# A change to a kernel

A Trainium2 kernel in raw Bass. Each change is traced through the code before it is run; then its result is given, and at the end why.

## The inputs

From the reference program:

~~~python
D_MODEL = 1024
BATCH = 1
SEQ = 512
DEPTH = 2
DEC_BATCH = 8
DEC_SEQ = 1
PAST_LEN = 256
PAGE_SIZE = 128
N_A = DEPTH // 2
N_B = DEPTH - N_A
HEAD_DIM = 64
N_HEADS = D_MODEL // (2 * HEAD_DIM)
QK_DIM = N_HEADS * 2 * HEAD_DIM
V_DIM = N_HEADS * 2 * HEAD_DIM
D_FF = ((8 * D_MODEL // 3 + 255) // 256) * 256
CONV_WIDTH = 31
ROPE_THETA = 10000.0
Q_BLOCK = 128
EPS = 1e-6
LAMBDA_STD = 0.1
kernel_name = "yoco_conformer_diffattn_step"
_drawn_inputs = setup_inputs
def setup_inputs(seed: int = 0) -> dict:
    key = jax.random.key(seed)
    ks = jax.random.split(key, 32)
    n_pages = PAST_LEN // PAGE_SIZE
    n_pool = (DEC_BATCH * n_pages * 5) // 4
    f32 = jnp.float32
    nrm = lambda k, shape, s: jax.random.normal(k, shape, f32) * s
    gain = lambda k, shape: 1.0 + 0.02 * jax.random.normal(k, shape, f32)
    page_table = jax.random.permutation(ks[5], n_pool)[:DEC_BATCH * n_pages]
    page_table = page_table.reshape(DEC_BATCH, n_pages).astype(jnp.int32)
    return {
        "x_prompt": nrm(ks[0], (BATCH, SEQ, D_MODEL), 1.0),
        "x_sample": nrm(ks[1], (DEC_BATCH, DEC_SEQ, D_MODEL), 1.0),
        "state_conv": nrm(ks[2], (N_A, DEC_BATCH, CONV_WIDTH - 1, D_MODEL), 0.5),
        "cache_k": nrm(ks[3], (n_pool, PAGE_SIZE, N_HEADS, 2 * HEAD_DIM), 1.0),
        "cache_v": nrm(ks[4], (n_pool, PAGE_SIZE, N_HEADS, 2 * HEAD_DIM), 1.0),
        "page_table": page_table,
        "norm_ffn": gain(ks[6], (DEPTH, 2, D_MODEL)),
        "ffn_w_in": nrm(ks[7], (DEPTH, 2, D_MODEL, 2 * D_FF), D_MODEL ** -0.5),
        "ffn_w_out": nrm(ks[8], (DEPTH, 2, D_FF, D_MODEL), D_FF ** -0.5),
        "norm_mix": gain(ks[9], (DEPTH, D_MODEL)),
        "conv_w_in": nrm(ks[10], (N_A, D_MODEL, 2 * D_MODEL), D_MODEL ** -0.5),
        "conv_b_in": nrm(ks[11], (N_A, 2 * D_MODEL), 0.02),
        "conv_dw": nrm(ks[12], (N_A, CONV_WIDTH, D_MODEL), CONV_WIDTH ** -0.5),
        "conv_dw_b": nrm(ks[13], (N_A, D_MODEL), 0.02),
        "conv_ln_g": gain(ks[14], (N_A, D_MODEL)),
        "conv_ln_b": nrm(ks[15], (N_A, D_MODEL), 0.02),
        "conv_w_out": nrm(ks[16], (N_A, D_MODEL, D_MODEL), D_MODEL ** -0.5),
        "conv_b_out": nrm(ks[17], (N_A, D_MODEL), 0.02),
        "kv_norm": gain(ks[18], (D_MODEL,)),
        "w_kv": nrm(ks[19], (D_MODEL, QK_DIM + V_DIM), D_MODEL ** -0.5),
        "w_q": nrm(ks[20], (N_B, D_MODEL, QK_DIM), D_MODEL ** -0.5),
        "lambda_q1": nrm(ks[21], (N_B, HEAD_DIM), LAMBDA_STD),
        "lambda_k1": nrm(ks[22], (N_B, HEAD_DIM), LAMBDA_STD),
        "lambda_q2": nrm(ks[23], (N_B, HEAD_DIM), LAMBDA_STD),
        "lambda_k2": nrm(ks[24], (N_B, HEAD_DIM), LAMBDA_STD),
        "subln_g": gain(ks[25], (N_B, 2 * HEAD_DIM)),
        "w_o": nrm(ks[26], (N_B, V_DIM, D_MODEL), V_DIM ** -0.5),
        "norm_final": gain(ks[27], (D_MODEL,)),
    }
def setup_inputs(seed=0):
    import zlib
    import numpy as np
    out = dict(_drawn_inputs(seed))
    spreads = {}
    factors = {'norm_ffn': 3.76,
     'norm_mix': 2.667,
     'conv_b_in': 2.754,
     'conv_ln_g': 3.259,
     'conv_ln_b': 2.867,
     'kv_norm': 2.906,
     'lambda_q1': 4.077,
     'lambda_k1': 6.874,
     'subln_g': 41.346,
     'norm_final': 9.702,
     'conv_b_out': 5.392}
    for name, (base, spread) in spreads.items():
        noise = np.random.default_rng([zlib.crc32(name.encode()), seed]).standard_normal(out[name].shape)
        drawn = base * np.exp(spread * noise) if base else spread * noise
        out[name] = __import__('jax').numpy.asarray(drawn.astype(out[name].dtype))
    for name, factor in factors.items():
        out[name] = (out[name] * factor).astype(out[name].dtype)
    return out
~~~

## The kernel

This version passes the check below. Parts that the changes do not touch are left out, as marked.

~~~python
import math
from contextlib import ExitStack
import numpy as np
import concourse.bass as bass
from concourse import mybir
from concourse.alu_op_type import AluOpType as ALU
F32 = mybir.dt.float32
F32R = mybir.dt.float32r
BF16 = mybir.dt.bfloat16
I32 = mybir.dt.int32
ACT = mybir.ActivationFunctionType
AX = mybir.AxisListType
P = 128
D = 1024
KD = D // P
SEQ = 512
NS = 8
T = SEQ + NS
HALF = T // 2
FF = 2816
KF = FF // P
HEADS = 8
HD = 64
CW = 31
PAST = 256
PAGE = 128
NPG = PAST // PAGE
NPOOL = NS * NPG * 5 // 4
EPS = 1e-6
SCALE = HD ** -0.5
LAM_INIT = 0.8 - 0.6 * math.exp(-0.3 * 1)
KW = KF // 2
MIX = KF - KD
NEG = -1.0e30
VEC = {}
# ... lines 36 to 40 left out
NVEC = _at
C_ID, C_ROT, C_MASK, C_PAIR, C_EVEN, C_ODD = 0, P, 2 * P, 3 * P, 3 * P + HD, 3 * P + HD + 1
NCST = C_ODD + 1
DVE_TAPS, PE_TAPS, ACT_TAPS = 18, 6, 7
# ... lines 45 to 50 stand in the diff
        self.groups = chunks // 4
        self.chunk0 = self.unit0 = self.pair0 = self.h0 = self.set = self.next = None
def plan(w_in, w_out, c_in, c_out, w_kv, w_q, w_o):
    def pair(w, half):
        v = w.rearrange("(k p) (a m c) -> a p m k c", p=P, a=2, c=P)
        return lambda g, c: v[(c % 2) ^ half, :, 2 * g + c // 2, :, :]
# ... lines 57 to 68 left out
    chunk = unit = pairs = h = sets = 0
# ... lines 70 to 83 left out
def trunk(nc, xT, vec_d, cst_d, rope_d, lam_d, stateT, state, cache_k, cache_v, pages, w_in, w_out, c_in, c_out,
          w_kv, w_q, w_o, y_d, conv_d, new_state_d, k_d, v_d, vs_d):
    q_dram = nc.dram_tensor("q_dram", (HEADS, NS * P), F32, kind="Internal").ap()
    phases = plan(w_in, w_out, c_in, c_out, w_kv, w_q, w_o)
    KIND = {}
# ... lines 89 to 91 left out
    with ExitStack() as ctx:
        def sb(name, shape, dt=F32):
            return ctx.enter_context(nc.sbuf_tensor(name, shape, dt))
        def sem(name):
            return ctx.enter_context(nc.semaphore(name))
        cursor = [-(-nc.sbuf_base // 32) * 32]
        top = cursor[0]
        def place(name, shape, dt=F32, at=None):
            size = int(np.prod(shape[1:])) * (2 if dt == BF16 else 4)
            if at is None:
                at = cursor[0]
# ... lines 103 to 121 left out
        cst = place("cst", [P, NCST])
# ... lines 123 to 144 left out
        junk, = (place("junk", [P, P], at=where["vec"][0] + VEC["dw"] * 4),)
        XG, HH, HL = where["xg_hi"][0], where["h_hi"][0], where["h_lo"][0]
        room = MIX * T * 4
        def over(base, size, items):
            made, at = [], base
            for name, shape in items:
                made.append(place(name, shape, at=at))
                at = where[name][1]
            assert at <= base + size, (items, at - base - size)
            return made
        lam_row, lam_prod = over(HH, room, [("lam_row", [1, 4, HD]), ("lam_prod", [1, 2, HD])])
        conv, made_0 = over(HL, room, [("conv", [P, KD, T]), ("made_0", [P, ACT_TAPS - 1, SEQ])])
        glu, conv_b, tail, diag, made_1 = over(HH, room, [
            ("glu", [P, 2, CW - 1 + T]), ("conv_b", [P, SEQ]), ("tail", [P, KD, CW - 1 + NS]), ("diag", [P, 2, PE_TAPS, P]),
            ("made_1", [P, ACT_TAPS, SEQ])])
        STATE_TILES = 4
        past, = over(HH + (KF - STATE_TILES) * T * 4, STATE_TILES * T * 4, [("past", [P, KD, CW - 1, NS])])
# ... lines 162 to 168 stand in the diff
        cs_q, kprod = over(HL + KF * T * 4 - late, late, [("cs_q", [P, 2, T]), ("kprod", [P, NPG * BATCH, P])])
# ... lines 170 to 179 stand in the diff
        ps_rot = ps_all[:, 6:8, 0:HALF]
        q_bank = ps_all[:, 5:6, 0:HALF].broadcast_to([P, 2, HALF])
        def halves(ap):
            return ap.rearrange("p (a b) -> p a b", a=2)
# ... lines 184 to 226 left out
        dve_self = sem("dve_self")
        in_kt, in_vt = sem("in_kt"), sem("in_vt")
        vec_in = sem("vec_in")
        x_in = [sem(f"x_in{i}") for i in range(4)]
# ... lines 231 to 236 stand in the diff
        scores_done = sem("scores_done")
        max_done = sem("max_done")
        exp_done = sem("exp_done")
        a_done = sem("a_done")
        aT_done = sem("aT_done")
        aT_copied = sem("aT_copied")
        o_done = sem("o_done")
        o_taken, o_var, o_inv, o_normed, o_turned = sem("o_taken"), sem("o_var"), sem("o_inv"), sem("o_normed"), sem("o_turned")
        o_hi_made = sem("o_hi_made")
        o_lo_made = sem("o_lo_made")
        kprod_done = sem("kprod_done")
        kred_done = sem("kred_done")
        d_new, d_scores, d_max, d_exp, d_weights = (sem(n) for n in ("d_new", "d_scores", "d_max", "d_exp", "d_weights"))
        d_turned, d_turned_read, d_out, d_squared, d_stat, d_normed = (
            sem(n) for n in ("d_turned", "d_turned_read", "d_out", "d_squared", "d_stat", "d_normed"))
# ... lines 252 to 269 left out
        def groups(engine, ph, body, first=False, last=False):
# ... lines 271 to 292 left out
        def col(name, i):
            at = VEC[name] + i
            return vec[:, at:at + 1] if isinstance(at, int) else vec[:, bass.ds(at, 1)]
        def at(tensor, m):
# ... lines 297 to 305 left out
        EARLY = 5
        LN_DIRECT = 5
        ln_sq = [t_out[:, 0, :], t_out[:, 1, :], t_act[:, 1, :]]
        Q0 = KIND["q"][0].unit0
# ... lines 310 to 318 stand in the diff
        def diagonal(m, i):
            return diag[:, (m + i // PE_TAPS) % 2 if isinstance(m, int) else m, i % PE_TAPS, :]
        products = [[made_0[:, i, :] for i in range(ACT_TAPS - 1)] + [sq[:, 0, 0:SEQ]],
                    [made_1[:, i, :] for i in range(ACT_TAPS)]]
# ... lines 323 to 325 left out
        def _(sp):
            def load_chunk(ph, g, c):
                n = ph.chunk0 + 4 * g + c
                if not (isinstance(n, int) and n < 4):
                    wait_then_address(sp, weights_ready, n - 3)
                dst = raw[:, c, 0:ph.tiles * P].rearrange("p (k c) -> p k c", c=P)
                sp.dma_start(dst, ph.weights(g, c)).then_inc(raw_full[c], 16)
            def load_k(i, page_ids):
                h, j = divmod(i, 2)
                if i >= 2:
                    sp.wait_ge(kprod_done, i - 1)
                for g in range(NPG):
                    for b in range(BATCH):
                        pg = page_ids[NPG * (BATCH * j + b) + g]
# ... lines 340 to 348 stand in the diff
                sp.dma_start(qb[:, :, :].rearrange("p b f -> p (b f)"), q_dram[h:h + 1, :].broadcast_to([P, NS * P])
                             ).then_inc(qb_full, 16)
            def load_v(n, i, page_ids):
                if n:
                    sp.wait_ge(v_page_used, i // NPG + 1)
                strip = cache_v[bass.ds(page_ids[i], 1), :, n * SEQ:(n + 1) * SEQ].rearrange("a t f -> (a t) f")
                sp.dma_start(v_pages[:, i, :], strip).then_inc(v_page_full[i], 16)
            def queries(ph):
# ... lines 357 to 361 left out
                sp.wait_ge(chunk_used, ph.chunk0)
                page_ids = [sp.value_load(pages_s[0:1, i:i + 1], min_val=0, max_val=NPOOL - 1) for i in range(NS * NPG)]
# ... lines 364 to 367 left out
                for h in range(HEADS):
                    pass_q(h)
                    if h == 6:
                        sp.wait_ge(chunk_used, ph.chunk0 + ph.chunks)
# ... lines 372 to 385 left out
            sp.dma_start(vec[:, :], vec_d).then_inc(vec_in, 16)
            for i in range(len(x_in)):
                k = slice(i * KD // len(x_in), (i + 1) * KD // len(x_in))
                if i < 2:
                    half = slice(i * KD // 2, (i + 1) * KD // 2)
                    dst = raw[:, 0, i * KD // 2 * P:(i + 1) * KD // 2 * P].rearrange("p (k c) -> p k c", c=P)
                    sp.dma_start(dst, first_chunk.weights(0, 0)[:, half, :]).then_inc(raw_full[0] if i else first_half, 16)
                sp.dma_start(x[:, k, :], xT[:, k, :]).then_inc(x_in[i], 16)
            load_chunk(first_chunk, 0, 1)
            sp.dma_start(cst[:, :], cst_d).then_inc(inputs, 16)
            sp.dma_start(lam_row[0:1, :, :], lam_d).then_inc(inputs, 16)
            sp.dma_start(pages_s[0:1, :], pages).then_inc(inputs, 16)
            load_chunk(first_chunk, 0, 2)
            load_chunk(first_chunk, 0, 3)
            sp.dma_start(past[:, :, :, :], stateT).then_inc(in_state, 16)
# ... lines 401 to 412 left out
            sp.wait_ge(kv_out, N_KV_OUT)
            sp.wait_ge(out_done, N_OUT)
        @block.tensor
        def _(pe):
            def chunk(ph, g, c, between=(), tiles=None, halves=(0, 1), to=None):
                n = ph.chunk0 + 4 * g + c
                u = ph.unit0 + (4 * g + c if ph.per == 1 else 2 * g + c // 2)
                part = c % ph.per
                slot = c % 2 if ph.per == 1 else c // 2
                tiles = tiles or range(ph.tiles)
                very_first = isinstance(n, int) and n == 0
                if very_first:
                    pe.wait_ge(first_lo, 1)
                else:
                    pe.wait_ge(weights_ready, n + 1)
                if part == 0 and not (isinstance(u, int) and u < 2):
                    pe.wait_ge(drained, u - 1)
                opening = isinstance(g, int) and g == 0 and (c < ph.per or ph.kind == "conv_out" and c == 1) and ph.kind != "v"
                last_v = ph.kind == "v" and g == ph.groups - 1 and c == 3
                for k in tiles:
                    if very_first and k == KD // 2:
                        pe.wait_ge(weights_ready, 1)
                    if k in between:
                        between[k]()
                    kk = part * ph.tiles + k
                    if ph.kind == "down":
                        hi, lo, need = h_hi[:, kk], h_lo[:, kk], (h_ready, ph.h0 - KF + kk + 1)
                    elif ph.kind == "conv_out":
                        hi, lo, need = h_hi[:, MIX + kk], h_lo[:, MIX + kk], (h_ready, ph.h0 - KD + kk + 1)
                    elif ph.kind == "o":
                        hi, lo, need = h_hi[:, MIX + kk], h_lo[:, MIX + kk], (o_lo_made, HEADS + halves[-1])
                    else:
                        hi, lo, need = xg_hi[:, kk], xg_lo[:, kk], (xg_ready, KD * ph.set + kk + 1)
                    if opening:
                        pe.wait_ge(*need)
                    for i, (w, m) in enumerate(((w_hi, hi), (w_hi, lo), (w_lo, hi))):
                        for s in halves:
                            mm = nc.tensor.matmul(to[:, s, :] if to else unit[slot][:, s, :], w[:, c % 2, k * P:(k + 1) * P],
                                                  m[:, s * HALF:(s + 1) * HALF], start=kk == 0 and i == 0,
                                                  stop=kk == ph.per * ph.tiles - 1 and i == 2)
                    if last_v and k < KD - 1:
                        mm.then_inc(xg_free, 1)
                if tiles[-1] == ph.tiles - 1:
                    if halves[-1] == 1:
                        mm.then_inc(chunk_used, 1)
                    elif ph.kind == "q":
                        mm.then_inc(half_done, 1)
            def mean(m, src, out):
                for s in range(2):
                    mm = nc.tensor.matmul(out[:, s, :], ones_d[:, :], src[:, s * HALF:(s + 1) * HALF],
                                          start=m == 0, stop=m == KD - 1)
                return mm
            def tap_products(m):
# ... lines 466 to 469 left out
                for i in range(n):
                    if i % PE_TAPS == 0:
                        pe.wait_ge(diag_made, PE_TAPS * m + min(i + PE_TAPS, n))
                    mm = nc.tensor.matmul(ps_all[:, 4 + m % 2, :], diagonal(m, i), glu[:, m % 2, v + i:v + i + SEQ],
                                          start=i == 0, stop=i == n - 1)
                mm.then_inc(pe_tapped, 1)
# ... lines 476 to 480 left out
            def layer_norm(made):
                tap_products(KD - 1)
                for m in range(KD - 3, KD):
                    mm = conv_mean(m)
                mm.then_inc(mean_done, 1)
# ... lines 486 to 491 left out
            def variance(sums, free):
# ... lines 493 to 497 left out
                for s in range(2):
                    mm = nc.tensor.matmul(ps_stat[:, s, :], ones_d[:, :], acc[:, s * HALF:(s + 1) * HALF], start=True, stop=True)
                mm.then_inc(var_done, 1)
# ... lines 501 to 506 left out
            def turn_v(m):
# ... lines 508 to 512 left out
                for t in range(SEQ // P):
                    mm = nc.tensor.transpose(ps_all[:, 6, t * P:(t + 1) * P], t_gate[:, m % 2, t * P:(t + 1) * P],
                                             cst[:, C_ID:C_ID + P])
                mm.then_inc(v_turned, 1)
            def scores(s):
                h, t = divmod(s, SEQ // P)
                keys = (t + 1) * P
                if t == 0:
                    pe.wait_ge(rope_done, KD + h + 1)
                if s >= 2:
                    pe.wait_ge(exp_done, s - 1)
                else:
                    pe.wait_ge(drained, Q0 + s + 1)
                for c in range(2):
                    rows = slice(c * HD, (c + 1) * HD)
                    nc.tensor.matmul(ps_all[:, 2 * (s % 2) + c, 0:keys], q_slots[rows, h % Q_SLOTS, t * P:(t + 1) * P],
                                     kT[rows, h, 0:keys], start=True, stop=False)
                for c in range(2):
                    mm = nc.tensor.matmul(ps_all[:, 2 * (s % 2) + c, keys - P:keys], ident_b[:, :], mask_b[:, :],
                                          start=False, stop=True)
                mm.then_inc(scores_done, 1)
            def turn_a(s):
# ... lines 535 to 540 stand in the diff
                mm.then_inc(aT_done, 1)
            def values(s):
                h, t = divmod(s, SEQ // P)
                pe.wait_ge(aT_copied, s + 1)
                if s:
                    pe.wait_ge(o_taken, s)
                for k in range(t + 1):
                    mm = nc.tensor.matmul(ps_all[:, 6, t * P:(t + 1) * P], aT[s % 2][:, k, :],
                                          vT[:, k, h * P:(h + 1) * P], start=k == 0, stop=k == t)
                mm.then_inc(o_done, 1)
            def turn_o(h):
                pe.wait_ge(o_normed, h + 1)
                if h:
                    pe.wait_ge(o_lo_made, h)
# ... lines 555 to 560 stand in the diff
                if i == 0:
                    pe.wait_ge(drained, Q0 + m)
                if i == 2:
                    pe.wait_ge(half_drained, k + 1)
                half = KD // 2
                chunk(ph, m // 4, m % 4, tiles=range(i % 2 * half, (i % 2 + 1) * half), halves=(i // 2,), to=q_bank)
            def sample_scores(n):
                rows, mine = slice(n * HD, (n + 1) * HD), slice(n * BATCH, (n + 1) * BATCH)
                pe.wait_ge(d_new, 1 + 2 * (n + 1))
                pe.wait_ge(o_lo_made, (SCORES_AT[n] - 8) // 4 + 1)
                pe.wait_ge(kred_done, HEADS * (n + 1))
                for g in range(NPG):
                    nc.tensor.matmul(ps_all[rows, 7, g * P:(g + 1) * P], s_dec[:, g, mine].rearrange("p h j -> p (h j)"),
                                     cst[:, C_ID:C_ID + P], start=True, stop=True)
                nc.tensor.matmul(ps_all[rows, 7, PAST:PAST + 1], z_dec[:, mine].rearrange("p h b c -> p (h b c)"),
                                 ones_d[:, 0:1], start=True, stop=True).then_inc(d_scores, 1)
# ... lines 577 to 582 stand in the diff
                nc.tensor.matmul(ps_all[:, 7, 2 * HD:2 * HD + half], p_dec[rows, PAST:PAST + 1].broadcast_to([HD, P]),
                                 cst[rows, C_PAIR + n * half:C_PAIR + (n + 1) * half], start=True, stop=True).then_inc(d_turned, 1)
            def sample_values(n, b):
                pe.wait_ge(d_turned_read, n + 1)
                if n == 0 and b == 0:
# ... lines 588 to 598 stand in the diff
                chunk(q, 0, 0, {EARLY: lambda: variance(sums, (rstd_made, made))})
# ... lines 600 to 606 stand in the diff
                    if s < 4 * (KD - Q_FIRST):
# ... lines 608 to 613 stand in the diff
                            pe.wait_ge(drained, Q0 + Q_FIRST)
                        values(s - 1)
                    h, t = divmod(s - 7, 4)
                    if t == 0 and 0 <= h < HEADS:
# ... lines 618 to 623 stand in the diff
                    if s in TURN_AT:
                        turn_samples(TURN_AT.index(s))
# ... lines 626 to 632 stand in the diff
                o = KIND["o"][0]
                chunk(o, 0, 0, tiles=range(KD // 2), halves=(0,))
                pe.wait_ge(d_inv, 2)
                nc.tensor.matmul(ps_all[:, 4, 0:HD], inv[0:HD, 0:1].broadcast_to([HD, P]), cst[0:HD, C_ID:C_ID + HD],
                                 start=True, stop=True).then_inc(d_spread, 1)
                chunk(o, 0, 0, tiles=range(KD // 2, KD), halves=(0,))
                chunk(o, 0, 1, halves=(0,))
            sums = 0
            made = 0
            for ph in phases:
                if fresh(ph):
                    sums += KD
                def ramp():
                    half = KD // 2
                    chunk(ph, 0, 0, tiles=range(half))
                    for k in range(half):
                        chunk(ph, 0, 1, tiles=range(k, k + 1))
# ... lines 650 to 693 left out
        def _(act):
            def round_hi(ph, g, c):
# ... lines 696 to 700 left out
                nc.scalar.activation(w_hi[:, c % 2, 0:w], raw[:, c, 0:w], ACT.Copy).then_inc(hi_made, 1)
            def ahead(ph, g, c):
                to = coming(ph, g, c)
                if to:
                    round_hi(*to)
            def x_hi(s, m):
                nc.scalar.activation(xg_hi[:, m, :], x[:, m, :], ACT.Copy, scale=gain(s, m)).then_inc(xg_hi_made, 1)
# ... lines 708 to 718 left out
            half = KD // 2 * P
# ... lines 720 to 723 left out
            nc.scalar.activation(w_hi[:, 0, 0:half], raw[:, 0, 0:half], ACT.Copy).then_inc(first_hi, 1)
            for m in range(KD):
# ... lines 726 to 728 left out
                if m == 1:
                    act.wait_ge(raw_full[0], 16)
                    nc.scalar.activation(w_hi[:, 0, half:2 * half], raw[:, 0, half:2 * half], ACT.Copy).then_inc(hi_made, 1)
# ... lines 732 to 739 left out
            nc.scalar.activation(ident_b[:, :], cst[:, C_ID:C_ID + P], ACT.Copy).then_inc(mask_made, 1)
            nc.scalar.activation(mask_b[:, :], cst[:, C_MASK:C_MASK + P], ACT.Copy).then_inc(mask_made, 1)
# ... lines 742 to 744 left out
            def up(ph):
                def body(g):
                    for q in range(2):
# ... lines 748 to 759 left out
                        nc.scalar.activation(at(h_hi, 2 * g + q), t_out[:, q, :], ACT.Copy).then_inc(h_hi_made, 1)
                groups(act, ph, body, first=True, last=True)
            def residual(ph):
                key = (ph.kind, ph.j)
                sums = SUMS_BEFORE[key]
                def body(g):
                    for c in range(4):
# ... lines 767 to 770 left out
                        if c % ph.per == ph.per - 1:
# ... lines 772 to 774 left out
                            if final:
                                nc.scalar.activation(sq[:, slot, :], at(x, m), ACT.Square).then_inc(squared, 1)
# ... lines 777 to 781 left out
                            else:
                                nc.scalar.activation(sq[:, slot, :], at(x, m), ACT.Square).then_inc(squared, 1)
                groups(act, ph, body, last=True)
            def conv_in(ph):
# ... lines 786 to 823 left out
                for m in range(KD):
# ... lines 825 to 827 left out
                    to = sq[:, m % 2, :] if m < LN_DIRECT else ln_sq[m - LN_DIRECT]
                    nc.scalar.activation(to, conv[:, m, :], ACT.Square).then_inc(squared, 1)
                act.dma_start(conv_d, tail[:, :, :]).then_inc(out_done, 16)
                root()
                for m in range(KD):
# ... lines 833 to 836 left out
                    nc.scalar.activation(h_hi[:, MIX + m, :], t_act[:, m % 2, :], ACT.Copy).then_inc(h_hi_made, 1)
            def swap(r, u):
                act.wait_ge(drained, u + 1)
                for b in range(4):
                    to, of = b * (HD // 2), (b ^ 1) * (HD // 2)
                    act.dma_start(t_out[to:to + HD // 2, r % 2, :], t_gate[of:of + HD // 2, r % 2, :]).then_inc(swapped[r % 2], 16)
# ... lines 843 to 854 left out
            def store_v(m):
                act.wait_ge(v_turned, m + 1)
                nc.scalar.activation(v_tok[:, m, :], ps_all[:, 6, :], ACT.Copy).then_inc(v_copied, 1)
# ... lines 858 to 876 left out
            def attention():
                def exps(s):
# ... lines 879 to 882 left out
                    for c in range(2):
                        e = nc.scalar.activation(pr[:, s % 2, c, 0:keys], ps_all[:, 2 * (s % 2) + c, 0:keys], ACT.Exp,
                                                 bias=nmx[:, s % 2, c:c + 1],
                                                 accum_out=lsum[:, s // 4 % 2, s % 4, c:c + 1])
                    e.then_inc(exp_done, 1)
# ... lines 888 to 895 stand in the diff
                    if s + 1 < STEPS:
                        exps(s + 1)
                    if s < STEPS:
                        keys = (s % 4 + 1) * P
# ... lines 900 to 905 stand in the diff
                        act.wait_ge(d_max, n + 1)
                        nc.scalar.activation(p_dec[rows, :], ps_all[rows, 7, 0:PAST + 1], ACT.Exp, bias=mx_s[rows, 1:2],
                                             accum_out=mx_s[rows, 2:3]).then_inc(d_exp, 1)
                    if 1 <= s <= STEPS:
                        h, t = divmod(s - 1, 4)
                        act.wait_ge(o_done, s)
                        o_t = ps_all[:, 6, t * P:(t + 1) * P]
                        nc.scalar.activation(junk[:, :], o_t, ACT.Square, accum_out=ssq[:, h % 2, t:t + 1])
                        nc.scalar.activation(o_raw[h % 2][:, t, :], o_t, ACT.Copy).then_inc(o_taken, 1)
# ... lines 915 to 918 left out
                    if t == 0 and 0 <= h < HEADS:
                        if h >= HEADS // 2:
                            act.wait_ge(kprod_done, 2 * HEADS - 1 if h == HEADS // 2 else 2 * HEADS)
# ... lines 922 to 924 left out
                act.wait_ge(d_out, 1)
                nc.scalar.activation(dec_sq[:, :], dec_o[:, :], ACT.Square).then_inc(d_squared, 1)
                act.wait_ge(d_normed, 1)
                nc.scalar.activation(h_hi[:, MIX:KF, SEQ:T], dec_n[:, :].rearrange("p (h b) -> p h b", h=HEADS),
                                     ACT.Copy, scale=sub_g[:, 0:1]).then_inc(o_hi_made, 1)
# ... lines 930 to 949 left out
        def _(dve):
# ... lines 951 to 962 left out
            def ahead(ph, g, c):
                to = coming(ph, g, c)
# ... lines 965 to 970 left out
            def rms():
# ... lines 972 to 979 left out
                nc.vector.scalar_tensor_tensor(rstd[:, :], acc[:, :], 1.5, rstd[:, :], ALU.add, ALU.mult).then_inc(rstd_made, 1)
# ... lines 981 to 984 left out
            def first_sum(m):
# ... lines 986 to 988 left out
                nc.vector.tensor_tensor(acc[:, :], acc[:, :], sq[:, m % 2, :], ALU.add).then_inc(summed, 2 if m == 1 else 1)
            half = KD // 2 * P
            dve.wait_ge(first_hi, 1)
            nc.vector.tensor_tensor(w_lo[:, 0, 0:half], raw[:, 0, 0:half], w_hi[:, 0, 0:half], ALU.subtract).then_inc(first_lo, 1)
# ... lines 993 to 1008 left out
            nc.vector.tensor_reduce(lam_s[0:1, 0:2], lam_prod[0:1, :, :], AX.X, ALU.add).then_inc(lam_step, 1)
# ... lines 1010 to 1019 left out
            def up(ph):
# ... lines 1021 to 1032 left out
                def past_taps(g):
# ... lines 1034 to 1036 left out
                    nc.vector.tensor_tensor(weighed[:, :, :], past[:, bass.ds(m, 1)].rearrange("p a j b -> p (a j) b"),
                                            w.unsqueeze(2).broadcast_to([P, CW - 1, NS]), ALU.mult).then_inc(weighed_done, 1)
                    dve.wait_ge(weighed_done, g)
                    to = state_sum[:, bass.ds(m, 1), :].rearrange("p a b -> p (a b)")
                    nc.vector.tensor_reduce(to, weighed[:, :, :].rearrange("p j b -> p b j"), AX.X, ALU.add).then_inc(state_added, 1)
                    dve.wait_ge(state_added, g)
                    nc.vector.tensor_scalar(to, to, col("dw_b", m), None, ALU.add).then_inc(state_ready, 1)
# ... lines 1044 to 1053 left out
            def residual(ph):
                s = SET_AFTER[ph.kind, ph.j]
                def body(g):
                    for c in range(4):
# ... lines 1058 to 1061 left out
                        if last:
                            op, by = {"down": (ALU.mult, 0.5), "o": (ALU.mult, 1.0)}.get(ph.kind) or (ALU.add, col("b_out", m))
                            xm = halves(at(x, m))
                            nc.vector.scalar_tensor_tensor(xm, unit[slot], by, xm, op, ALU.add).then_inc(drained, 1)
                        if c == 3 and isinstance(m, int) and m == KD - 1:
                            sums = SUMS_BEFORE[ph.kind, ph.j] + KD
                            if ph is not last_phase:
                                dve.wait_ge(squared, SQUARES_BEFORE[ph.kind, ph.j] + KD)
                                dve.wait_ge(summed, sums - 1)
                                nc.vector.tensor_tensor(acc[:, :], acc[:, :], sq[:, slot, :], ALU.add).then_inc(summed, 1)
# ... lines 1072 to 1097 left out
            def finish(m, q):
# ... lines 1099 to 1101 left out
                nc.vector.tensor_tensor(a, a, ps_all[:, 4 + q, :], ALU.add).then_inc(conv_done, 1)
            def conv_in(ph):
# ... lines 1104 to 1109 left out
                def body(g):
                    for q in range(2):
# ... lines 1112 to 1117 left out
                        nc.vector.scalar_tensor_tensor(glu[:, q, CW - 1:CW - 1 + T], t_out[:, q, :], col("b_in", m), t_act[:, q, :],
                                                       ALU.add, ALU.mult).then_inc(glu_done, 1)
# ... lines 1120 to 1131 left out
                        nc.vector.tensor_tensor(a, a, b, ALU.add).then_inc(joined, 1)
# ... lines 1133 to 1138 left out
                nc.vector.tensor_tensor(a, a, products[1][0], ALU.add).then_inc(joined, 1)
# ... lines 1140 to 1142 left out
                for m in range(KD):
                    cm = halves(conv[:, m, :])
                    nc.vector.tensor_tensor(cm, cm, ps_rot, ALU.subtract).then_inc(centred, 1)
                for i in range(1, KD - LN_DIRECT):
# ... lines 1147 to 1149 left out
                    nc.vector.tensor_tensor(acc[:, :], acc[:, :] if i > 1 else ln_sq[0], ln_sq[i], ALU.add).then_inc(ln_summed, 1)
# ... lines 1151 to 1197 left out
            def attention():
# ... lines 1199 to 1203 left out
                def combine(s):
# ... lines 1205 to 1211 left out
                    nc.vector.scalar_tensor_tensor(at_n[:, e, 0:keys], pr[:, e, 1, 0:keys], coef[:, e:e + 1], pr[:, e, 0, 0:keys],
                                                   ALU.mult, ALU.add).then_inc(a_done, 1)
# ... lines 1214 to 1220 left out
                def half_query(m, s):
                    q, cols = KIND["q"][0], slice(s * HALF, (s + 1) * HALF)
# ... lines 1223 to 1231 left out
                def own_scores(n):
                    mine = slice(n * BATCH, (n + 1) * BATCH)
                    dve.wait_ge(q_s_made, BATCH * (n + 1))
# ... lines 1235 to 1238 left out
                    for c in range(2):
                        rows = slice(c * HD, (c + 1) * HD)
                        nc.vector.scalar_tensor_tensor(z_dec[rows, mine, :, c], q_s[rows, mine, :], float(D),
                                                       kT[rows, mine, SEQ:T], ALU.mult, ALU.mult).then_inc(d_new, 1)
                def strip_scores(i):
                    h, j = divmod(i, 2)
                    dve.wait_ge(k_full[i % 2], 16 * NPG * BATCH * (h + 1))
# ... lines 1246 to 1249 left out
                    nc.vector.tensor_tensor(kprod[:, :, :].rearrange("p (g b) f -> p g b f", g=NPG), strips, q, ALU.mult
                                            ).then_inc(kprod_done, 1)
                    dve.wait_ge(kprod_done, i + 1)
                    nc.vector.tensor_reduce(s_dec[:, :, h, BATCH * 2 * j:BATCH * 2 * (j + 1)],
                                            kprod[:, :, :].rearrange("p (g b) (c d) -> p g (b c) d", g=NPG, c=2), AX.X, ALU.add
                                            ).then_inc(kred_done, 1)
                def sample_maxima(n):
                    rows = slice(n * HD, (n + 1) * HD)
                    dve.wait_ge(d_scores, n + 1)
                    nc.vector.tensor_reduce(mx_s[rows, 1:2], ps_all[rows, 7, 0:PAST + 1], AX.X, ALU.max, negate=True).then_inc(d_max, 1)
                def sample_weights(n):
                    rows = slice(n * HD, (n + 1) * HD)
                    dve.wait_ge(d_exp, n + 1)
                    link(nc.vector.reciprocal(mx_s[rows, 3:4], mx_s[rows, 2:3]))
                    link(nc.vector.tensor_tensor(mx_s[rows, 0:1], mx_s[rows, 3:4], pairco[rows, :], ALU.mult))
                    nc.vector.tensor_scalar(p_dec[rows, :], p_dec[rows, :], mx_s[rows, 0:1], None, ALU.mult).then_inc(d_weights, 1)
                def take_weights(n):
# ... lines 1267 to 1273 stand in the diff
                dve.wait_ge(in_rope[1], 16)
                whole_query(0)
                next_weights(0)
# ... lines 1277 to 1283 left out
                for s in range(STEPS + 6):
                    if s < STEPS:
                        combine(s)
                    if s + 2 < STEPS:
# ... lines 1288 to 1297 left out
                    if t == 0 and 0 <= h < HEADS:
                        l0 = lsum[:, h % 2, :, 0]
                        link(nc.vector.scalar_tensor_tensor(var[:, 0:SEQ // P], l0, EPS, l0, ALU.mult, ALU.mult))
                        dve.wait_ge(o_taken, SEQ // P * (h + 1))
                        nc.vector.scalar_tensor_tensor(var[:, 0:SEQ // P], ssq[:, h % 2, :], 1.0 / P, var[:, 0:SEQ // P],
                                                       ALU.mult, ALU.add).then_inc(o_var, 1)
                    h, t = divmod(s - 8, 4)
                    if t == 0 and 0 <= h < HEADS:
                        dve.wait_ge(o_hi_made, h + 1)
                        if h == HEADS // 2:
                            dve.wait_ge(rope_done, 2 * KD)
                        nc.vector.scalar_tensor_tensor(h_lo[:, MIX + h, 0:SEQ], ps_all[:, 7, :], sub_g[:, 0:1], h_hi[:, MIX + h, 0:SEQ],
                                                       ALU.mult, ALU.subtract).then_inc(o_lo_made, 1)
                    if s in (SCORES_AT[0] - 3, SCORES_AT[1] - 3):
                        own_scores(s > SCORES_AT[0])
                    if s - 1 in SCORES_AT:
                        sample_maxima(SCORES_AT.index(s - 1))
                    if s - 2 in SCORES_AT:
                        sample_weights(SCORES_AT.index(s - 2))
# ... lines 1317 to 1324 stand in the diff
                nc.vector.tensor_tensor(dec_n[:, :], ps_all[:, 4, 0:HD], dec_o[:, :], ALU.mult).then_inc(d_normed, 1)
                dve.wait_ge(o_hi_made, HEADS + 1)
                nc.vector.scalar_tensor_tensor(h_lo[:, MIX:KF, SEQ:T], dec_n[:, :].rearrange("p (h b) -> p h b", h=HEADS),
                                               sub_g[:, 0:1], h_hi[:, MIX:KF, SEQ:T], ALU.mult, ALU.subtract).then_inc(o_lo_made, 1)
            for ph in phases:
# ... lines 1330 to 1335 left out
                elif ph.kind == "conv_in":
                    conv_in(ph)
                elif ph.kind == "k":
                    rotary(ph)
                elif ph.kind == "q":
# ... lines 1341 to 1350 left out
        def _(pool):
# ... lines 1352 to 1380 left out
            def add_products():
                def into_conv(m):
                    pool.wait_ge(seven_added, 16 * (m + 1))
                    pool.wait_ge(conv_done, m + 1)
                    pool.dma_start(conv[:, m, 0:SEQ], products[m % 2][0], accum_op=ALU.add).then_inc(conv_added, 16)
                for m in range(KD):
                    p, pairs = products[m % 2], shares(m)[2] // 2
                    for i in range(pairs):
                        pool.wait_ge(products_made, ACT_TAPS * m + 2 * i + 2)
                        pool.dma_start(p[2 * i], p[2 * i + 1], accum_op=ALU.add).then_inc(pair_added[i], 16)
# ... lines 1391 to 1394 left out
                    pool.dma_start(p[0], p[2], accum_op=ALU.add).then_inc(four_added, 16)
# ... lines 1396 to 1399 left out
                    pool.dma_start(p[4], p[6], accum_op=ALU.add).then_inc(three_added, 16)
                    pool.wait_ge(four_added, 16 * (m + 1))
                    pool.wait_ge(three_added, 16 * (m + 1))
                    pool.dma_start(p[0], p[4], accum_op=ALU.add).then_inc(seven_added, 16)
            def load_for(ph):
# ... lines 1405 to 1408 left out
                elif ph.kind == "q":
                    pool.dma_start(cs_q[:, :, :], rope_d).then_inc(in_rope[1], 16)
                    pool.wait_ge(kv_out, N_KV_OUT)
                    pool.dma_start(kT[:, :, :], k_d).then_inc(in_kt, 16)
                    pool.dma_start(vT[:, :, :], v_d.rearrange("(t p) f -> p t f", p=P)).then_inc(in_vt, 16)
            def rotary(ph):
                def both(r):
                    pool.wait_ge(sin_done, r + 1)
                    pool.wait_ge(cos_done, r + 1)
                    nc.gpsimd.tensor_tensor(k_new[:, r, :], t_act[:, r % 2, :], t_out[:, r % 2, :], ALU.add).then_inc(rope_done, 1)
# ... lines 1419 to 1425 left out
            def attention():
                def rope(m):
                    r, slot = KD + m, m % Q_SLOTS
# ... lines 1429 to 1432 left out
                    if m >= Q_SLOTS:
                        pool.wait_ge(scores_done, SEQ // P * (m - Q_SLOTS + 1))
                    nc.gpsimd.tensor_tensor(q_s[:, m, :], t_act[:, r % 2, SEQ:T], t_out[:, r % 2, SEQ:T], ALU.add).then_inc(q_s_made, 1)
                    nc.gpsimd.tensor_tensor(q_slots[:, slot, 0:SEQ], t_act[:, r % 2, 0:SEQ], t_out[:, r % 2, 0:SEQ], ALU.add
# ... lines 1437 to 1439 left out
                    power(SEQ // P).then_inc(o_inv, 1)
                    pool.wait_ge(o_inv, h + 1)
                    nc.gpsimd.tensor_tensor(o_raw[h % 2], o_raw[h % 2], inv[:, 0:SEQ // P].unsqueeze(2).broadcast_to([P, SEQ // P, P]),
                                            ALU.mult).then_inc(o_normed, 1)
# ... lines 1444 to 1449 stand in the diff
                    head_power(h)
                pool.wait_ge(d_inv, 1)
                power(1, HD).then_inc(d_inv, 1)
            def power(n, rows=P):
                return nc.gpsimd.tensor_tensor(inv[0:rows, 0:n], var[0:rows, 0:n], minus_half[0:rows, 0:n], ALU.pow)
            for ph in phases:
# ... lines 1456 to 1458 left out
                elif ph.kind == "conv_in":
                    add_products()
                    squares[0] += KD
                elif ph.kind == "k":
                    rotary(ph)
                elif ph.kind == "q":
                    attention()
                elif ph.kind == "v":
                    for m in range(KD):
                        pool.wait_ge(drained, V0 + m + 1)
                        nc.gpsimd.tensor_copy(v_s[:, m, :], t_gate[:, m % 2, SEQ:T]).then_inc(vs_copied, 1)
                else:
                    add_squares()
def kernel(**inputs):
# ... lines 1473 to 1483 left out
    cst = np.concatenate([np.eye(P, dtype=f32), rot, np.where(i[None, :] > i[:, None], NEG, 0.0).astype(f32),
# ... lines 1485 to 1520 left out
~~~

## The check

Each version is built for the chip and then run in the instruction-level simulator with its race detector on. The run must end, and the outputs must be finite and agree with the reference within bounds. A version can fail by a data race, a semaphore race, a deadlock, NaN or inf, wrong values, a read of memory that it has not written, or a refusal by the build. The simulator fills memory that was never written with NaN and refuses most reads of bytes that still belong to an earlier tile.

## Change 1, to the kernel above

~~~diff
--- before.py
+++ after.py
@@ -45,6 +45,7 @@
 LAST_TAPS = (16, 11, 4)
 BATCH = NS // 2
 Q_FIRST, Q_SLOTS = 3, 3
+AT_STEP = BATCH * NS + 1
 class Phase:
     def __init__(self, kind, tiles, chunks, per, weights, j=0):
         self.kind, self.tiles, self.chunks, self.per, self.weights, self.j = kind, tiles, chunks, per, weights, j
@@ -162,7 +163,8 @@
         weighed, = over(where["sq"][0], 2 * T * 4, [("weighed", [P, CW - 1, NS])])
         k_new, = over(HL, room, [("k_new", [P, KD, T])])
         cs_k, v_tok = over(HH, room, [("cs_k", [P, 2, T]), ("v_tok", [P, KD, SEQ])])
-        kT, q_slots, at_n = over(HH, room, [("kT", [P, KD, T]), ("q_slots", [P, Q_SLOTS, T]), ("at_n", [P, 2, SEQ])])
+        kT, q_slots, at_n, q_t = over(HH, room, [("kT", [P, KD, T]), ("q_slots", [P, Q_SLOTS, T]), ("at_n", [P, 2, SEQ]),
+                                             ("q_t", [P, 2, P])])
         vT, pr, qb = over(HL, room, [("vT", [P, SEQ // P, D]), ("pr", [P, 2, 2, SEQ]), ("qb", [P, NS, P])])
         late = (KF - MIX) // 2 * T * 4
         k_strips, = over(HH + KF * T * 4 - late, late, [("k_strips", [P, 2, NPG * BATCH, P])])
@@ -170,10 +172,11 @@
         v_pages, = over(XG, 2 * KD * T * 4, [("v_pages", [P, NS * NPG, SEQ])])
         w_all, = over(where["w_hi"][0], 4 * KW * P * 4, [("w_all", [P, 4, KW * P])])
         aT = [w_all[:, :, KD * P + e * P:KD * P + (e + 1) * P] for e in range(2)]
+        av = pr[:, 0, 0, :]
         own, dec_o, dec_sq, dec_n, z_dec, s_dec, p_dec, at_dec, q_s = over(where["acc"][0], 3 * T * 4, [
             (n, [P, HD]) for n in ("own", "dec_o", "dec_sq", "dec_n")] + [
             ("z_dec", [P, HEADS, NS, 2]), ("s_dec", [P, NPG, HEADS, NS * 2]), ("p_dec", [P, PAST + 1]),
-            ("at_dec", [P, NPG, HD]), ("q_s", [P, HEADS, NS])])
+            ("at_dec", [P, NPG, NS * AT_STEP]), ("q_s", [P, HEADS, NS])])
         ps_all = ctx.enter_context(nc.psum_tensor("ps_all", [P, 8, 512], F32))
         unit = [ps_all[:, 2 * s:2 * s + 2, 0:HALF] for s in range(2)]
         ps_stat = ps_all[:, 4:6, 0:HALF]
@@ -231,6 +234,8 @@
         k_full = [sem(f"k_full{s}") for s in range(2)]
         v_page_full = [sem(f"v_page_full{i}") for i in range(NS * NPG)]
         q_stored, qb_full = sem("q_stored"), sem("qb_full")
+        q_turned, q_copied = sem("q_turned"), sem("q_copied")
+        d_cleared, d_av_copied, d_av_turned = sem("d_cleared"), sem("d_av_copied"), sem("d_av_turned")
         half_done, half_drained = sem("half_done"), sem("half_drained")
         q_s_made = sem("q_s_made")
         v_page_used = sem("v_page_used")
@@ -310,9 +315,11 @@
         K0 = KIND["k"][0].unit0
         V0 = KIND["v"][0].unit0
         STEPS = HEADS * (SEQ // P)
-        SCORES_AT = (12, 28)
-        TURN_AT = (14, 30)
-        V_AT = {23: (0, 0), 24: (0, 2), 25: (0, 4), 26: (0, 6), 32: (1, 0), 33: (1, 2), 34: (1, 4), 35: (1, 6)}
+        SCORES_AT = (12, 26)
+        TURN_AT = (14, 29)
+        V_AT = {22: (0, 0), 23: (0, 1), 24: (0, 2), 25: (0, 3), 26: (0, 4), 27: (0, 5), 28: (0, 6), 29: (0, 7),
+                31: (1, 0), 32: (1, 2), 33: (1, 4), 34: (1, 6)}
+        QUERY_TURN = {1: 1, 2: 2, 6: 3, 10: 4, 14: 5, 18: 6, 22: 7}
         K_AT = {s: i for i, s in enumerate((1, 2, 3, 4, 5, 6, 8, 10, 12, 14, 16, 18, 20, 22, 24, 25))}
         def shares(m):
             return LAST_TAPS if isinstance(m, int) and m == KD - 1 else (DVE_TAPS, PE_TAPS, ACT_TAPS)
@@ -340,9 +347,8 @@
                         strip = cache_k[bass.ds(pg, 1), :, h * P:(h + 1) * P].rearrange("a t f -> (a t) f")
                         sp.dma_start(k_strips[:, i % 2, BATCH * g + b, :], strip).then_inc(k_full[i % 2], 16)
             def pass_q(h):
-                sp.wait_ge(q_s_made, h + 1)
-                sp.dma_start(q_dram[h].rearrange("(b f) -> f b", b=NS), q_s[:, h, :],
-                             allow_slow_non_contiguous=True).then_inc(q_stored, 16)
+                sp.wait_ge(q_copied, h + 1)
+                sp.dma_start(q_dram[h].rearrange("(b f) -> b f", b=NS), q_t[0:NS, h % 2, :]).then_inc(q_stored, 16)
                 sp.wait_ge(q_stored, 16 * (h + 1))
                 if h:
                     sp.wait_ge(kprod_done, 2 * h)
@@ -535,6 +541,10 @@
                 pe.wait_ge(a_done, s + 1)
                 if s:
                     pe.wait_ge(aT_copied, s)
+                if s - 1 in QUERY_TURN:
+                    pe.wait_ge(q_copied, QUERY_TURN[s - 1] + 1)
+                if s == 0:
+                    pe.wait_ge(q_copied, 1)
                 for k in range(s % (SEQ // P) + 1):
                     mm = nc.tensor.transpose(ps_all[:, 4, k * P:(k + 1) * P],
                                              at_n[:, s % 2, k * P:(k + 1) * P], cst[:, C_ID:C_ID + P])
@@ -555,6 +565,9 @@
                 for t in range(SEQ // P):
                     mm = nc.tensor.transpose(ps_all[:, 7, t * P:(t + 1) * P], o_raw[h % 2][:, t, :], cst[:, C_ID:C_ID + P])
                 mm.then_inc(o_turned, 1)
+            def turn_q(m):
+                pe.wait_ge(q_s_made, m + 1)
+                nc.tensor.transpose(ps_all[0:NS, 4, 3 * P:4 * P], q_s[:, m, :], cst[:, C_ID:C_ID + P]).then_inc(q_turned, 1)
             def piece(s):
                 ph, (k, i) = KIND["q"][0], divmod(s, 4)
                 m = Q_FIRST + k
@@ -577,6 +590,7 @@
             def turn_samples(n):
                 rows, half = slice(n * HD, (n + 1) * HD), HD // 2
                 pe.wait_ge(d_weights, n + 1)
+                pe.wait_ge(o_lo_made, (TURN_AT[n] - 8) // 4 + 1)
                 for g in range(NPG):
                     nc.tensor.matmul(ps_all[:, 7, g * HD:g * HD + half], p_dec[rows, g * P:(g + 1) * P],
                                      cst[rows, C_PAIR + n * half:C_PAIR + (n + 1) * half], start=True, stop=True)
@@ -588,11 +602,10 @@
                     pe.wait_ge(drained, Q0 + KD)
                 for g in range(NPG):
                     pe.wait_ge(v_page_full[NPG * b + g], 16 * (n + 1))
-                for h in range(BATCH):
-                    at = n * HD // 2 + h * NS + b
-                    for g in range(NPG):
-                        mm = nc.tensor.matmul(ps_all[:, 5, at:at + 1], v_pages[:, NPG * b + g, h * P:(h + 1) * P],
-                                              at_dec[:, g, at:at + 1], start=g == 0, stop=g == NPG - 1)
+                cols = BATCH * NS
+                for g in range(NPG):
+                    mm = nc.tensor.matmul(ps_all[n * cols:(n + 1) * cols, 5, :], at_dec[:, g, b * cols:(b + 1) * cols],
+                                          v_pages[:, NPG * b + g, :], start=b == 0 and g == 0, stop=b == NS - 1 and g == NPG - 1)
                 mm.then_inc(v_page_used, 1)
             def attention():
                 q = KIND["q"][0]
@@ -600,7 +613,7 @@
                 chunk(q, 0, 1)
                 pe.wait_ge(in_kt, 16)
                 pe.wait_ge(mask_made, 2)
-                chunk(q, 0, 2, {KD - 3: lambda: scores(0), KD - 1: lambda: scores(1)}, to=ps_rot)
+                chunk(q, 0, 2, {KD - 4: lambda: turn_q(0), KD - 3: lambda: scores(0), KD - 1: lambda: scores(1)}, to=ps_rot)
                 for s in range(STEPS + 4):
                     if s + 2 < STEPS:
                         scores(s + 2)
@@ -608,6 +621,8 @@
                         piece(s)
                     if s < STEPS:
                         turn_a(s)
+                    if s in QUERY_TURN:
+                        turn_q(QUERY_TURN[s])
                     if 1 <= s <= STEPS:
                         if s == 1:
                             pe.wait_ge(in_vt, 16)
@@ -618,6 +633,8 @@
                         for n in range(2):
                             if TURN_AT[n] < s <= TURN_AT[n] + 4:
                                 pe.wait_ge(d_turned_read, n + 1)
+                            elif SCORES_AT[n] < s <= TURN_AT[n]:
+                                pe.wait_ge(d_exp, n + 1)
                         turn_o(h)
                     if s in SCORES_AT:
                         sample_scores(SCORES_AT.index(s))
@@ -626,7 +643,15 @@
                     if s in V_AT:
                         n, b = V_AT[s]
                         sample_values(n, b)
-                        sample_values(n, b + 1)
+                        if n:
+                            sample_values(n, b + 1)
+                pe.wait_ge(d_av_copied, 1)
+                pe.wait_ge(o_taken, STEPS)
+                for h in range(HEADS):
+                    at_f = h % BATCH * P
+                    mm = nc.tensor.matmul(ps_all[:, 6, h * NS:(h + 1) * NS], av[0:HD, at_f:at_f + P],
+                                          cst[0:HD, C_ID + h * NS:C_ID + (h + 1) * NS], start=True, stop=True)
+                mm.then_inc(d_av_turned, 1)
                 pe.wait_ge(d_squared, 1)
                 nc.tensor.matmul(ps_all[0:HD, 4, 0:1], dec_sq[:, :], ones_d[:, 0:1], start=True, stop=True
                                  ).then_inc(d_stat, 1)
@@ -888,8 +913,14 @@
                 def next_query(m):
                     ahead(KIND["q"][0], m // 4, m % 4)
                     swap(KD + m, Q0 + m)
+                def copy_q(m):
+                    act.wait_ge(q_turned, m + 1)
+                    if m >= 2:
+                        act.wait_ge(q_stored, 16 * (m - 1))
+                    nc.scalar.activation(q_t[0:NS, m % 2, :], ps_all[0:NS, 4, 3 * P:4 * P], ACT.Copy).then_inc(q_copied, 1)
                 next_query(0)
                 next_query(1)
+                copy_q(0)
                 exps(0)
                 next_query(2)
                 for s in range(STEPS + 5):
@@ -900,6 +931,8 @@
                         act.wait_ge(aT_done, s + 1)
                         nc.scalar.activation(aT[s % 2][:, 0:s % 4 + 1, :], ps_all[:, 4, 0:keys].rearrange("p (k c) -> p k c", c=P),
                                              ACT.Copy).then_inc(aT_copied, 1)
+                    if s in QUERY_TURN:
+                        copy_q(QUERY_TURN[s])
                     if s - 1 in SCORES_AT:
                         n = SCORES_AT.index(s - 1)
                         rows = slice(n * HD, (n + 1) * HD)
@@ -1267,7 +1300,12 @@
                     half = HD // 2
                     cols = slice(n * half, (n + 1) * half)
                     dve.wait_ge(d_turned, n + 1)
-                    nc.vector.tensor_copy(at_dec[:, :, cols], ps_all[:, 7, 0:NPG * HD].rearrange("p (g c) -> p g c", c=HD)[:, :, 0:half])
+                    dve.wait_ge(d_cleared, 1)
+                    if n:
+                        dve.wait_ge(v_page_used, NS)
+                    for g in range(NPG):
+                        to = at_dec[:, g, :].rearrange("p (b c) -> p b c", c=AT_STEP)[:, :, 0:BATCH * NS:NS]
+                        nc.vector.tensor_copy(to, ps_all[:, 7, g * HD:g * HD + half].rearrange("p (h b) -> p b h", h=BATCH))
                     nc.vector.tensor_tensor(own[:, cols], ps_all[:, 7, 2 * HD:2 * HD + half],
                                             v_s[:, n * BATCH:(n + 1) * BATCH, :].rearrange("p h b -> p (h b)"), ALU.mult
                                             ).then_inc(d_turned_read, 1)
@@ -1317,8 +1355,10 @@
                     if s - 1 in TURN_AT:
                         take_weights(TURN_AT.index(s - 1))
                 dve.wait_ge(v_page_used, 2 * NS)
+                nc.vector.tensor_copy(av[0:HD, :], ps_all[0:HD, 5, :]).then_inc(d_av_copied, 1)
+                dve.wait_ge(d_av_turned, 1)
                 dve.wait_ge(d_turned_read, 2)
-                nc.vector.tensor_tensor(dec_o[:, :], ps_all[:, 5, 0:HD], own[:, :], ALU.add).then_inc(d_out, 1)
+                nc.vector.tensor_tensor(dec_o[:, :], ps_all[:, 6, 0:HD], own[:, :], ALU.add).then_inc(d_out, 1)
                 dve.wait_ge(d_stat, 1)
                 nc.vector.tensor_scalar(var[0:HD, 0:1], ps_all[0:HD, 4, 0:1], D / P, EPS, ALU.mult, ALU.add).then_inc(d_inv, 1)
                 dve.wait_ge(d_spread, 1)
@@ -1444,6 +1484,8 @@
                 pool.wait_ge(in_rope[1], 16)
                 for m in range(Q_FIRST):
                     rope(m)
+                    if m == 0:
+                        nc.gpsimd.memset(at_dec[:, :, :], 0.0).then_inc(d_cleared, 1)
                 for h in range(HEADS):
                     if h + Q_FIRST < KD:
                         rope(h + Q_FIRST)
~~~

### Trace

1. Hunks in the diff's order.
 - `AT_STEP` = 33.
 - New `q_t` [P,2,128] after `at_n`; `av = pr[:, 0, 0, :]`; `at_dec` grows to [P,2,264].
 - New semaphores: `q_turned`, `q_copied`, `d_cleared`, `d_av_copied`, `d_av_turned`.
 - `SCORES_AT`, `TURN_AT` and `V_AT` move; `QUERY_TURN` is new.
 - `pass_q` stores from `q_t` rather than from `q_s`.
 - `turn_a` gains `q_copied` waits; `turn_q` writes bank 4.
 - `turn_samples` gains an `o_lo_made` wait; `sample_values` becomes 32-row matmuls into bank 5.
 - PE turns `av` into bank 6; ACT gains `copy_q`.
 - DVE spreads the weights and copies bank 5 to `av`; Pool clears `at_dec`.

2. Space. `kT` 16640 + `q_slots` 6240 + `at_n` 4096 + `q_t` 1024 = 28000 bytes, against `room` = 14·2080 = 29120. The `acc` group is 1024 + 512 + 1024 + 1056 + 2112 + 256 = 5984 against 6240. Both fit.

3. Is the spread of weights indexed correctly? The view with `c=AT_STEP` and `0:BATCH * NS:NS` puts (b,h) at column 33b + 8h, which is 32b + (8h + b). The last is 231 + 24 = 255, below 264. `sample_values` reads `b * cols:(b + 1) * cols`, a block of 32, so only row 8h + b is nonzero in block b. The source `"p (h b) -> p b h"` keeps the order h·8 + b. Output row n·32 + 8h + b holds that query against all four heads' columns. The final matmul picks rows 8h..8h+7 with the identity and columns `h % BATCH * P`. Values are right.

4. Are the zeros written first? Pool's memset follows `rope(0)`, and `dve.wait_ge(d_cleared, 1)` precedes the first copy. For n = 1 the same positions are rewritten after `v_page_used` reaches 8, when all n = 0 matmuls are complete. The owner of the grown bytes beyond `acc` is in left-out lines. The `weighed` overlay gives `sq` 2·T·4 bytes, which would make up the rest of 3·T·4, but the printed lines do not fix the adjacency.

5. Bank 5 accumulation. n = 0 opens at b = 0, g = 0 on partitions 0..31, and n = 1 on 32..63. The Trainium skill's PSUM page clears written bits per bank and 32-partition quadrant, so the second opening does not disturb the first. `q_bank` also uses bank 5, but its pieces end at s = 19 and `pe.wait_ge(drained, Q0 + KD)` covers the handover.

6. `av` overlays `pr[:, 0, 0, :]`. Its last user is step 30: ACT's exponentials, then DVE's `combine(30)`. DVE writes `av` after its loop, behind `v_page_used` 16. PE waits `d_av_copied`, and for bank 6 waits `o_taken` 32. DVE then waits `d_av_turned` before reading. Ordered.

7. Bank 7 with the new times. Scores at 26 need `o_lo_made` 5, from DVE step 24. `turn_o(5)` at 27 waits `d_exp` 2. Turning at 29 needs `o_lo_made` 6, from DVE step 28. `turn_o(6)` at 31 waits `d_turned_read` 2, from DVE step 30, which needs `v_page_used` 8; PE's last n = 0 call is at 29. No cycle is visible.

8. `q_t` recycling. `copy_q(m)` for m ≥ 2 waits `q_stored` 16(m−1), the store of query m−2 from the same slot. `copy_q(0)` sits before `exps(0)`, and `turn_q(0)` is inserted at k = 4 of the chunk whose k = 5 issues `scores(0)`, so ACT waits for the same PE chunk as before. For `turn_q(3)` at s = 6, the piece for m = 3 ended at s = 3; the ACT step of its swap is in left-out lines.

9. Bank 4. `turn_a(s)` writes columns from 0 of bank 4 and raises `aT_done`. ACT then copies `ps_all[:, 4, 0:keys]` on all 128 partitions and raises `aT_copied`. On PE, `turn_q(QUERY_TURN[s])` follows directly after `turn_a(s)` and writes `ps_all[0:NS, 4, 3 * P:4 * P]`: the same bank, quadrant 0. Is it held until ACT's copy ends?

10. The only wait in `turn_q` is `pe.wait_ge(q_s_made, m + 1)`. First trip, s = 1: `turn_a(1)` has waited `aT_copied` 1, meaning copy 0. Then `turn_q(1)` waits `q_s_made` 2, from Pool's rope of query 1, which depends on rotary work and not on copy 1. The wait for `aT_copied` 2 comes later, in `turn_a(2)`. ACT's read of columns 0:256 and PE's write of columns 384:512 are therefore unordered. Middle trip, s = 10: read 0:384, write 384:512, `q_s_made` 5, `aT_copied` known only to 10. Last, s = 22: same shape, `aT_copied` known to 22 while copy 22 needs 23.

11. Bytes are disjoint, since every chosen s has s % 4 of 1 or 2. Does disjointness close it? The Trainium skill's PSUM page says a TensorE write and a ScalarE read in one bank and quadrant collide even at disjoint columns, and that guarding must go by bank and quadrant. So it does not close. The opposite direction is guarded: `turn_a` waits `q_copied` before the next write, at s = 0 and s = 2 even though columns there do not overlap.

12. Could PE's short transpose always finish before ACT starts? It is issued right behind `turn_a`, and ACT starts on `aT_done`; if `q_s_made` arrives late the transpose lands inside the copy. No semaphore settles it.

13. Weighing: arithmetic, space, `av`, bank 7 and `q_t` hold. The fault met first is the unordered pair in bank 4, present at all seven entries of `QUERY_TURN`, first at s = 1. The forecast is a PSUM bank conflict between PE's `turn_q` and ACT's `aT` copy; the remaining doubt is whether detection goes by bank or by bytes.

Verdict before the run: it fails with a data race (chance of passing: 36 in 100).

### Result

The version failed with a data race.

~~~text
PsumBankConflict: PSUM bank conflict (core 0): Activation READ(ps_all) and the earlier PE WRITE(ps_all) both use PSUM bank 4, partitions 0-31, and nothing orders them: the earlier instruction is PE instruction #11737 and engine Activation is only synchronized with PE instructions through #11736.
Prior Instruction I-7065 :  PE Matmult wait:S[q_s_made]>=2 out=[dt.float32@ps_all_set+2432:[[4096, 8], [1, 128]]] in=[dt.float32@cst_64_set:[[450, 128], [1, 128]], dt.float32@q_s_119_set+8:[[64, 128], [1, 8]]] start_tensor_calc=True stop_tensor_calc=True is_transpose=True tile_size=(128, 32) tile_position=(0, 0)  update:S[q_turned]++1
Current Instruction I-10811 : ACT Activation wait:S[aT_done]>=2 out=[dt.float32@w_all_110_set+1152:[[5632, 128], [1408, 2], [1, 128]]] in=[dt.float32@ps_all_set+2048:[[4096, 128], [1, 256]], 0, 1, 0] func=ActivationFunctionType.Copy  update:S[aT_copied]++1
~~~

## Trying a fix

Steps 9 to 11 found it. PE #11737, which waits for `q_s_made` 2, is `turn_q(1)`; ACT's reader, on `aT_done` 2, is synchronized only through #11736. The repair can hold every looped `turn_q` for that step's `aT_copied`; all seven share one call site.

~~~diff
--- before.py
+++ after.py
@@ -623,4 +623,5 @@
                         turn_a(s)
                     if s in QUERY_TURN:
+                        pe.wait_ge(aT_copied, s + 1)
                         turn_q(QUERY_TURN[s])
                     if 1 <= s <= STEPS:
~~~

With `aT_copied` at s + 1, ACT's read of bank 4 has ended before `turn_q` writes, at all seven steps; `q_copied` already guards the way back. ACT copies `aT` before it enters `copy_q`, and `turn_a(s)` is already issued, so the wait closes no visible cycle. No bytes are added. What remains is a fault hidden behind s = 1: the swap schedule for queries 3 to 7 in left-out lines, or the late handovers of banks 5 to 7. Passing is more likely than not. Chance of passing: 77 in 100.

The patched version passed the check.

The pass confirms that `pe.wait_ge(aT_copied, s + 1)` cures the conflict that the message reports at s = 1, and that the check finds none at the six later looped transposes, which the failing message does not name; the patched version was not run on a chip. The wait gives up running the query's transpose during ACT's `aT` copy of that step, and bank 4 needs an order between the two. The forecast's doubt about the swap schedule rested on left-out lines, and the passing run met no fault there.

## Why change 1 failed

The deciding rule, order by bank and quadrant even where the bytes are disjoint, comes from the message and from the Trainium skill's PSUM page.

In the earlier kernel PE's next printed bank-4 write after `turn_a(s)` was `turn_a(s+1)`, whose line `pe.wait_ge(aT_copied, s)` there waits for s + 1, the end of copy s.

A run on a chip could go wrong too: that page says such an overlap raises `PSUM_COLLISION`, and that the reader mostly gets wrong data.

The trace in hindsight. The forecast before the failing run was right. Steps 10 and 11 decide the case and hold. The result settles step 13's doubt "by bank or by bytes": detection goes by bank and partitions. Step 4 left the room beyond `acc`, and step 8 the swap at the ACT step, to left-out lines; the patched version keeps both and passed the check. Step 10's claim about what Pool's rope depends on also rests partly on left-out lines. The runs showed no second fault.

To carry over. When a change puts a PE write into spare columns of a PSUM bank that another engine reads or writes, check that semaphores order that write and each such access to the bank in the same 32-partition quadrant, before it and after it; disjoint columns do not order them.
